# Two-layer backbone with attention and Hyena mixers and a routed expert MLP

A Trainium2 kernel in Tile, and a series of changes to it. Each change is traced through the code, then its result is given.

The kernel runs two layers, each a mixer followed by a mixture of experts, on activations `xT` held with features on partitions. Weight blocks are loaded by DMA, split into high and low F32R parts and multiplied on TensorE, while generators queued in `Background` (attention heads, Hyena channels, modulation vectors, the next layer's `filter`, the `post` sums) are stepped in between by `pump`, `force` and `drain`. In `moe`, router logits become the softmax `aff`, the 32 best tokens per expert become one-hot tiles `S`, and `gather`, `expert` and `scatter` process sixteen experts in groups of four. Rotating SBUF tiles come from tags with fixed slot counts (nine "a16", eight "a4", eight "a2", three "a1", 24 "t") and PSUM tiles from five "b", two "d" and one "m" bank. Tile orders engines and DMAs from the accesses to each tile, and a slot passes to the next tile of its tag only after the last access to the earlier one.

## The inputs

The reference program's inputs, by name, type and shape:

~~~text
x: float32 [1, 256, 1024]
c: float32 [1, 1024]
ctx: float32 [1, 256, 1024]
c_ctx: float32 [1024]
w_mod: float32 [2, 1024, 6144]
b_mod: float32 [2, 6144]
norm1_g: float32 [2, 1024]
norm2_g: float32 [2, 1024]
w_in: float32 [2, 1024, 10752]
diff_lambda: float32 [2, 4, 64]
diff_subln_g: float32 [2, 128]
hy_conv_w: float32 [2, 3, 3072]
hy_conv_b: float32 [2, 3072]
hy_ff_w1: float32 [2, 33, 64]
hy_ff_b1: float32 [2, 64]
hy_ff_w2: float32 [2, 64, 64]
hy_ff_b2: float32 [2, 64]
hy_ff_w3: float32 [2, 64, 2048]
hy_sin_freq: float32 [2, 64]
hy_bias: float32 [2, 1024]
swa_sink: float32 [2, 16]
w_branch: float32 [2, 3, 1024, 1024]
w_out: float32 [2, 1024, 1024]
router_w: float32 [2, 1024, 16]
moe_w1: float32 [2, 16, 1024, 1024]
moe_w3: float32 [2, 16, 1024, 1024]
moe_w2: float32 [2, 16, 1024, 1024]
final_g: float32 [1024]
~~~

## The kernel

This version passes the check below. Parts that the changes do not touch are left out, as marked.

~~~python
import math
from collections import deque
from contextlib import ExitStack
import numpy as np
import concourse.bass as bass
import concourse.tile as tile
from concourse import mybir
from concourse._compat import with_exitstack
F32 = mybir.dt.float32
F32R = mybir.dt.float32r
BF = mybir.dt.bfloat16
I32 = mybir.dt.int32
AF = mybir.ActivationFunctionType
OP = mybir.AluOpType
AX = mybir.AxisListType
D = 1024
KT = 8
T = 256
L = 2
NE = 16
CAP = 32
HD = 64
NH = 8
EPS = 1e-6
WINDOW = 128
GRID_W = 64
D_IN = 10752
O_DQ, O_DK, O_DV, O_HY, O_SQ, O_SK, O_SV, O_GT = 0, 1024, 2048, 3072, 6144, 7168, 7424, 7680
MAGIC = 12582912.0
PI_IN = 3.1415925
SWAP = list(range(16, 32)) + list(range(16))
BUFS = {"a16": 9, "a4": 8, "a2": 8, "a1": 3, "t": 24}
# ... lines 33 to 65 left out
class Arena:
    def __init__(self):
        self.free = []
        self.owed = 0
    def grow(self, slab):
        for i in range(8):
            self.free.append((slab, i))
    def alloc(self, task=None):
        if task is not None:
            task.used += 1
            assert task.used <= task.need
            self.owed -= 1
        slab, i = self.free.pop(0)
        return Slot(self, task, slab, i)
class Slot:
    def __init__(self, arena, task, slab, i):
        self.arena, self.task, self.slab, self.i = arena, task, slab, i
        self.ap = slab[:, i, :]
    def v(self, *shape):
        n = int(np.prod(shape))
        ap = self.ap[:, 0:n]
        if len(shape) == 1:
            return ap
        names = "abcd"[:len(shape)]
        kw = {c: m for c, m in zip(names[1:], shape[1:])}
        return ap.rearrange(f"p ({' '.join(names)}) -> p {' '.join(names)}", **kw)
    def drop(self):
        self.arena.free.append((self.slab, self.i))
        if self.task is not None:
            self.task.used -= 1
            self.arena.owed += 1
class Task:
    def __init__(self, group, gen, need):
        self.group, self.need, self.used = group, need, 0
        self.ready = 0.0
        self.gen = gen(self)
class Background:
    def __init__(self, width=4, rate=0.8):
        self.wait, self.live = deque(), deque()
        self.width, self.rate = width, rate
        self.credit = 0.0
        self.now = 0.0
        self.arena = Arena()
    def add(self, group, gen, need=0):
        self.wait.append(Task(group, gen, need))
    def start(self):
        ar = self.arena
        while self.wait and len(self.live) < self.width and \
                len(ar.free) - ar.owed >= self.wait[0].need:
            t = self.wait.popleft()
            ar.owed += t.need
            t.ready = self.now
            self.live.append(t)
    def step(self, t):
        t0 = self.now
        try:
            t.ready = next(t.gen)
            t.ready = self.now + t.ready
        except StopIteration:
            assert t.used == 0
            self.arena.owed -= t.need
            self.live.remove(t)
        self.credit -= self.now - t0
    def force(self):
        self.start()
        self.step(min(self.live, key=lambda t: t.ready))
    def pump(self, ns):
        self.credit = min(self.credit + ns * self.rate, 3000.0)
        self.start()
        if self.credit > 0:
            for t in self.live:
                if t.ready <= self.now:
                    self.step(t)
                    break
    def slot(self):
        while len(self.arena.free) - self.arena.owed < 1:
            self.force()
        return self.arena.alloc()
    def drain(self, group):
        while any(t.group == group for t in (*self.live, *self.wait)):
            self.force()
class Block:
    def __init__(self, srcs, hl, n, evac, pre=None):
        self.srcs, self.hl, self.n, self.evac, self.pre = srcs, hl, n, evac, pre
class Kernel:
    def __init__(self, ctx, tc, A, out, dbg=None, layers=L, stop=None):
        self.tc, self.nc, self.A, self.out, self.dbg = tc, tc.nc, A, out, dbg or {}
        self.layers, self.stop = layers, stop
        self.cnt = 0
        self.one = ctx.enter_context(tc.tile_pool(name="one", bufs=1))
        self.pool = ctx.enter_context(tc.tile_pool(name="rot", bufs=1))
        self.ps = ctx.enter_context(tc.tile_pool(name="ps", bufs=1, space=bass.MemoryType.PSUM))
        self.dram = ctx.enter_context(tc.tile_pool(name="scr", bufs=1, space=bass.MemoryType.DRAM))
        ctx.enter_context(tc.manual_schedule())
        self.bg = Background()
        self.Y, self.K = {}, {}
        self.flip = 0
    def sb(self, tag, shape, dt=F32, name="w"):
        self.cnt += 1
        return self.pool.tile(shape, dt, name=f"{name}_{self.cnt}", tag=tag, bufs=BUFS[tag])
    def keep(self, shape, dt=F32, name="k"):
        self.cnt += 1
        return self.one.tile(shape, dt, name=f"{name}_{self.cnt}")
    def bank(self, shape, tag="b"):
        self.cnt += 1
        return self.ps.tile(shape, F32, name=f"p_{self.cnt}", tag=tag, bufs={"b": 5, "d": 2, "m": 1}[tag])
    def tiny(self, n, dt=F32):
        return self.sb("t", [128, n], dt, "t")
    def mm(self, out, lhsT, rhs, start, stop, tiles=1):
        n = int(np.prod(out.shape[1:]))
        self.bg.now += max(56.0, n * (1.67 if lhsT.dtype == F32 else 0.42)) / tiles
        self.nc.tensor.matmul(out, lhsT=lhsT, rhs=rhs, start=start, stop=stop, skip_group_check=tiles > 1)
    def mm3(self, out, a, b, start, stop):
        (ah, al), (bh, bl) = a, b
        self.mm(out, ah, bh, start, False)
        self.mm(out, ah, bl, False, False)
        self.mm(out, al, bh, False, stop)
    def tr(self, out, in_):
        n = in_.shape[0]
        self.bg.now += 119.0
        self.nc.tensor.transpose(out, in_, self.ident[:n, :n])
    def acopy(self, out, in_, scale=1.0):
        self.nc.scalar.activation(out, in_, AF.Copy, scale=scale)
    def vcopy(self, out, in_):
        self.nc.vector.tensor_copy(out, in_)
    def copy(self, out, in_):
        self.flip ^= 1
        (self.acopy if self.flip else self.vcopy)(out, in_)
    def tt(self, out, a, b, op, eng=None):
        (eng or self.nc.vector).tensor_tensor(out=out, in0=a, in1=b, op=op)
    def stt(self, out, in0, scalar, in1, op0, op1):
        self.nc.vector.scalar_tensor_tensor(out=out, in0=in0, scalar=scalar, in1=in1, op0=op0, op1=op1)
    def ts(self, out, in0, s1, s2, op0, op1=None, eng=None):
        eng = eng or self.nc.vector
        if op1 is None:
            eng.tensor_scalar(out, in0, s1, None, op0=op0)
        else:
            eng.tensor_scalar(out, in0, s1, s2, op0=op0, op1=op1)
    def split(self, hi, lo, src, eng=None):
        self.acopy(hi, src)
        self.tt(lo, src, hi.bitcast(F32), OP.subtract, eng)
    def dump(self, name, ap):
        if name in self.dbg:
            self.nc.sync.dma_start(self.dbg[name], ap)
    def rsqrt(self, out, ssum, n, inv):
        nc = self.nc
        x = self.tiny(n)
        self.ts(x, ssum, inv, EPS, OP.mult, OP.add)
        sh = self.tiny(n, I32)
        self.ts(sh, x.bitcast(I32), 1, None, OP.logical_shift_right)
        yi = self.tiny(n, I32)
        self.ts(yi, sh, -1.0, 1597463007.0, OP.mult, OP.add)
        xh = self.tiny(n)
        self.ts(xh, x, -0.5, None, OP.mult)
        y = yi.bitcast(F32)
        for i in range(4):
            a = self.tiny(n)
            self.tt(a, y, y, OP.mult)
            self.tt(a, a, xh, OP.mult)
            o = out if i == 3 else self.tiny(n)
            self.stt(o, a, 1.5, y, OP.add, OP.mult)
            y = o
    def setup(self):
# ... lines 229 to 304 left out
        self.spill = self.dram.tile([128, KT, 512], F32, name="spill")
# ... lines 306 to 348 left out
        return rb
    def sq_add(self, pss, x, k, nt):
        sq = self.sb("a2", [128, nt * 128], name="sq")
        self.nc.scalar.activation(sq, x, AF.Square)
        for i in range(nt):
            self.mm(pss[:, i:i + 1], sq[:, i * 128:(i + 1) * 128], self.ones[:, 0:1], k == 0 and i == 0, k == KT - 1 and i == nt - 1)
    def bcast_rows(self, r, nt):
        p = self.bank([128, nt * 128])
        for i in range(nt):
            dg = self.sb("a1", [128, 128], name="dg")
            self.ts(dg, self.ident, r[:, i:i + 1], None, OP.mult)
            self.mm(p[:, i * 128:(i + 1) * 128], self.ones, dg, True, True)
        rb = self.sb("a2", [128, nt * 128], name="rb")
        self.vcopy(rb, p)
        return rb
    def mod_load(self, l, v, k):
        t = self.sb("a4", [128, D], name="wm")
        self.nc.sync.dma_start(t, self.A["w_mod"][l, k * 128:(k + 1) * 128, v * D:(v + 1) * D])
        self.mod_raw[l, v, k] = t
    def mod_vec(self, l, v, nxt=None, pause=True):
        acc = self.bank([128, 256], "m")
        for k in range(KT):
# ... lines 371 to 378 left out
            if pause:
                yield 5000.0
        m = self.sb("a1", [128, 256], name="mrow")
        self.vcopy(m, acc)
        if pause:
            yield 2000.0
        p = self.bank([128, 2, 4, 32])
        for i in range(2):
            self.tr(p[:, i].rearrange("p c j -> p (c j)"), m[:, i * 128:(i + 1) * 128])
        o = self.modc[l][:, v].rearrange("p (c i) s -> p c i s", i=2)
        b = self.prm[l]["bmod"][:, v * 8:(v + 1) * 8].rearrange("p (c i) -> p c i", i=2)
# ... lines 390 to 392 left out
    def mod_G(self, l, v):
        g = self.prm[l]["n1" if v == 1 else "n2"]
        m = self.modc[l][:, v]
        self.stt(m, m, 1.0, g[:, :, None].to_broadcast([128, KT, 2]), OP.add, OP.mult)
    def mod_rest(self):
        vs = [(0, 2), (0, 3), (0, 4), (0, 5), (1, 0), (1, 1), (1, 2), (1, 3), (1, 4), (1, 5)]
        self.mod_load(0, 2, 0)
        yield 3000.0
        for i, (l, v) in enumerate(vs):
            yield from self.mod_vec(l, v, vs[i + 1] if i < len(vs) - 1 else None)
            if v in (1, 4):
                self.mod_G(l, v)
            if (l, v) == (0, 4):
                self.router_prep(0)
            if (l, v) == (1, 4):
                self.router_prep(1)
    def router_prep(self, l):
        if l == 0:
            self.gw, self.cr = {}, {}
        ns = 2 if l < L - 1 else 1
        gw = self.keep([128, ns, KT, NE], name="gw")
        cr = self.keep([128, ns, NE], name="cr")
        p = self.bank([128, ns, NE])
        for s in range(ns):
            self.tt(gw[:, s], self.wr[:, l], self.modc[l][:, 4, :, s:s + 1].to_broadcast([128, KT, NE]), OP.mult)
            for k in range(KT):
                sh = self.sb("a1", [128, 128], name="shb")
                self.ts(sh, self.ones, self.modc[l][:, 3, k, s:s + 1], None, OP.mult)
                self.mm(p[:, s], sh, self.wr[:, l, k, :], k == 0, k == KT - 1)
        self.vcopy(cr, p)
        self.gw[l], self.cr[l] = gw, cr
    def dft_consts(self):
        t = self.sb("a16", [128, 2, 4, 2, 256], F32R, name="dfth")
        for j in range(2):
            raw = self.sb("a4", [128, 2, 2, 256], name="dftr")
            self.nc.scalar.dma_start(raw, self.A["dft"][:, 2 * j:2 * j + 2])
            self.split(t[:, 0, 2 * j:2 * j + 2], t[:, 1, 2 * j:2 * j + 2], raw)
        self.dft = [(t[:, 0, j], t[:, 1, j]) for j in range(4)]
    def sin_layer(self, p, l, j, a, n, z):
        f, b = self.hyc[:, l * 3:l * 3 + 1], self.hyc[:, l * 3 + j:l * 3 + j + 1]
        self.ts(a, p, b, f, OP.add, OP.mult)
        self.ts(n, a, 1.0 / (2.0 * math.pi), MAGIC, OP.mult, OP.add)
        self.ts(n, n, MAGIC, None, OP.subtract)
        c1 = 6.28125
        c2 = float((np.array(2 * math.pi - c1, np.float32).view(np.uint32) & np.uint32(0xFFFFF000)).view(np.float32))
        c3 = 2 * math.pi - c1 - c2
        for c in (c1, c2, c3):
            self.stt(a, n, -c, a, OP.mult, OP.add)
        self.ts(a, a, PI_IN, -PI_IN, OP.min, OP.max)
        self.nc.scalar.activation(z, a, AF.Sin)
    def filter(self, l):
        nc, A = self.nc, self.A
        fs = self.sb("a16", [128, 8, 512], name="fs")
        hs_ = fs.rearrange("p a (b c) -> p (a b) c", b=2)
        def part(i):
            return fs[:, i, :].rearrange("p (a c) -> p a c", a=2)
        emb = hs_[0:33, 10]
        w12 = hs_[0:64, 15, 0:128].rearrange("p (a c) -> p a c", a=2)
        arg, rnd, z = hs_[0:64, 12], hs_[0:64, 13], hs_[0:64, 14]
        W = 256
        w3, dec = part(0)[0:64], part(1)
        def load(c0):
            nc.sync.dma_start(w3, A["hy_ff_w3"][l].rearrange("f (d c) -> f d c", d=2)[:, :, c0:c0 + W])
            nc.sync.dma_start(dec, A["dec"].rearrange("(a p) c -> p a c", p=128)[:, :, c0:c0 + W])
        nc.sync.dma_start(emb, A["emb"])
        nc.sync.dma_start(w12[0:33, 0], A["hy_ff_w1"][l])
        nc.sync.dma_start(w12[:, 1], A["hy_ff_w2"][l])
        load(0)
        yield 3000.0
        p = self.bank([128, 256])
        self.mm(p[0:64], w12[0:33, 0], emb, True, True)
        self.sin_layer(p[0:64], l, 1, arg, rnd, z)
        yield 7000.0
        p = self.bank([128, 256])
        self.mm(p[0:64], w12[:, 1], z, True, True)
        self.sin_layer(p[0:64], l, 2, arg, rnd, z)
        yield 7000.0
        K = self.sb("a16", [128, 2, 2, D], name="K")
        for hf in range(D // W):
            c0 = hf * W
            h = [part(2), part(3)]
            for tt in range(2):
                for d in range(2):
                    p = self.bank([128, W])
                    self.mm(p, z[:, tt * 128:(tt + 1) * 128], w3[:, d, :], True, True)
                    self.tt(h[d][:, tt, :], p, dec[:, tt, :], OP.mult)
                yield 3000.0
            pn = self.bank([128, W])
            for i, (d, tt) in enumerate(((0, 0), (0, 1), (1, 0), (1, 1))):
                ab = hs_[:, 12 if i % 2 else 15]
                nc.scalar.activation(ab, h[d][:, tt, :], AF.Abs)
                self.mm(pn, self.ones, ab, i == 0, i == 3)
                if i % 2:
                    yield 2000.0
            rn = hs_[:, 13]
            if c0 + W < D:
                load(c0 + W)
            self.ts(rn, pn, EPS, None, OP.add)
            nc.vector.reciprocal(rn, rn)
            for j, op in enumerate((OP.add, OP.subtract)):
                hs = part(4 + j)
                if j == 0:
                    nc.vector.memset(h[1][0:1, 0, :], 0.0)
                self.tt(hs, h[0], h[1], op)
                hh = self.sb("a2", [128, 2, W], F32R, name="hh")
                hl = self.sb("a2", [128, 2, W], F32R, name="hl")
                self.split(hh, hl, hs)
                yield 3000.0
                dh, dl = self.dft[j]
                for ft in range(2):
                    p = self.bank([128, W])
                    for tt in range(2):
                        sl = slice(ft * 128, (ft + 1) * 128)
                        self.mm3(p, (dh[:, tt, sl], dl[:, tt, sl]), (hh[:, tt], hl[:, tt]), tt == 0, tt == 1)
                    self.tt(K[:, j, ft, c0:c0 + W], p, rn, OP.mult)
                    yield 0.0
        self.K[l] = K
    def make_h(self, rb, l, nt=512):
        hi = self.sb("a16", [128, KT, nt], F32R, name="hhi")
        lo = self.sb("a16", [128, KT, nt], F32R, name="hlo")
        m = self.modc[l]
        for k in range(KT):
            x = self.sb("a2", [128, nt], name="hx")
            self.tt(x, self.xT[:, k, :], rb, OP.mult)
            for s in range(2):
                v = x[:, s * 256:(s + 1) * 256]
                self.nc.scalar.activation(v, v, AF.Identity, bias=m[:, 0, k, s:s + 1], scale=m[:, 1, k, s:s + 1])
            self.split(hi[:, k, :], lo[:, k, :], x, self.nc.gpsimd if k % 2 else None)
        self.h = (hi, lo)
    def load_block(self, b):
        b.raw = self.sb("a4", [128, KT, 128], name="wraw")
        for (p, k, c), src in b.srcs:
            self.nc.sync.dma_start(b.raw[p, k, c], src)
    def split_block(self, b):
        b.wh = self.sb("a4", [128, KT, 128], F32R, name="wh")
        b.wl = self.sb("a4", [128, KT, 128], F32R, name="wl")
        self.split(b.wh, b.wl, b.raw, self.nc.gpsimd)
        b.raw = None
    def prefetch(self, bl, depth=3):
        for b in bl[:depth]:
            self.load_block(b)
        return depth
    def run_blocks(self, bl, nl, ahead=2):
        ns = 0
# ... lines 537 to 554 left out
    def rope(self, raw, n=256):
        v = raw[:, 0:n]
        sh = self.sb("a1", [128, n], name="sh")
        self.nc.vector.stream_shuffle(sh, v, mask=SWAP)
        self.tt(sh, sh, self.ropes, OP.mult, self.nc.gpsimd)
        self.tt(v, v, self.ropec, OP.mult)
        self.tt(v, v, sh, OP.add)
    def turn(self, w, task):
        n = w.n
        p = self.bank([128, n, 128])
        for i in range(n):
            self.tr(p[:, i], w.ap[:, i * 128:(i + 1) * 128])
        w.drop()
        o = self.bg.arena.alloc(task)
        o.n = n
        self.copy(o.v(n, 128), p)
        return o
    def diff_task(self, l, h, q, k, vr, nq):
        return lambda task: self.diff_gen(task, l, h, q, k, vr, nq)
    def diff_gen(self, task, l, h, q, k, vr, nq):
        nc = self.nc
        ar = self.bg.arena
# ... lines 577 to 607 left out
        def pv(t, w):
            n, wt = w.n, w.v(w.n, 128)
            p = self.bank([128, 128])
            for i in range(n):
                self.mm(p, wt[:, i], vt[:, 4 - n + i], i == 0, i == n - 1)
            w.drop()
            self.vcopy(y[:, t], p)
            jk = self.sb("a1", [128, 128], name="jk")
            nc.scalar.activation(jk, y[:, t], AF.Square, accum_out=ss[:, t:t + 1])
# ... lines 617 to 650 left out
    def swa_task(self, l, g, m, q, k, t, last):
        return lambda task: self.swa_gen(task, l, g, m, q, k, t, last)
    def swa_gen(self, task, l, g, m, q, k, t, last):
# ... lines 654 to 656 left out
        W = []
# ... lines 658 to 697 left out
    def conv(self, l, p, ci, ns):
        w, b = self.prm[l]["cw"], self.prm[l]["cb"]
        pv = p.rearrange("p (s t) -> p s t", s=ns)
        sl = self.bg.slot()
        u = sl.v(ns, 256)
        self.nc.scalar.activation(u, pv, AF.Identity, bias=b[:, ci:ci + 1], scale=w[:, 1, ci:ci + 1])
        self.stt(u[:, :, 1:], pv[:, :, :-1], w[:, 0, ci:ci + 1], u[:, :, 1:], OP.mult, OP.add)
        self.stt(u[:, :, :-1], pv[:, :, 1:], w[:, 2, ci:ci + 1], u[:, :, :-1], OP.mult, OP.add)
        return sl
    def hyena_task(self, l, c, u3, ns):
        return lambda task: self.hyena_gen(task, l, c, u3, ns)
    def hyena_gen(self, task, l, c, u3, ns):
# ... lines 710 to 725 left out
        U = []
# ... lines 727 to 734 left out
        K = self.K[l]
# ... lines 736 to 764 left out
    def mixer(self, l):
# ... lines 766 to 773 left out
        def H():
            return self.h
        def add(srcs, hl, n, evac, pre=None):
            bl.append(Block(srcs, hl, n, evac, pre))
        def cols(w, c0, n=128):
            return [((slice(0, 128), slice(0, KT), slice(0, n)), w.rearrange("(k p) n -> p k n", p=128)[:, :, c0:c0 + n])]
        def newY(b):
            def f():
                self.Y[l, b] = self.sb("a16", [128, KT, nt], name="Y")
            return f
        def ev_q(key, n, scale):
            def f(p):
                r = self.bg.slot()
                self.acopy(r.ap[:, 0:n], p, scale=scale)
                self.rope(r.ap)
                st[key] = r
            return f
        def pre_hy():
            self.bg.drain("filter")
            newY(1)()
        def pre_diff():
            newY(0)()
            for _ in range(2):
                self.bg.arena.grow(self.sb("a16", [128, 8, 512], name="arena"))
        def hyena_in():
            for c in range(KT):
                for j in range(3):
                    def ev_c(p, c=c, j=j):
                        st["u", j] = self.conv(l, p, j * 8 + c, ns)
                        if j == 2:
                            self.bg.add("hy", self.hyena_task(l, c, [st.pop(("u", i)) for i in range(3)], ns), 4)
                    add(cols(win, O_HY + j * D + c * 128), H, nt, ev_c, pre_hy if c == 0 and j == 0 else None)
        def diff_in():
            for h in range(NH):
                def ev_v(p, h=h):
                    vr = self.bg.slot()
                    self.acopy(vr.ap, p)
                    self.bg.add("diff", self.diff_task(l, h, st.pop("q"), st.pop("k"), vr, nq), 4)
                add(cols(win, O_DQ + h * 128), H, nt, ev_q("q", nt, 0.125), pre_diff if h == 0 else None)
                add(cols(win, O_DK + h * 128), H, 512, ev_q("k", 512, 1.0))
                add(cols(win, O_DV + h * 128), H, 512, ev_v)
        def branch(b, first, group):
            def pre():
                self.bg.drain(group)
                if full:
                    self.yb = tuple(self.sb("a16", [128, KT, nt], F32R, name="yb") for _ in range(2))
                else:
                    t = self.sb("a16", [128, 2, KT, nt], F32R, name="yb")
                    self.yb = (t[:, 0], t[:, 1])
                y = self.Y.pop((l, b))
                for k in range(KT):
                    self.split(self.yb[0][:, k], self.yb[1][:, k], y[:, k], nc.gpsimd if k % 2 else None)
            for j in range(KT):
                def ev_g(p):
                    g = self.bg.slot()
                    nc.scalar.activation(g.ap[:, 0:nt], p, AF.Tanh, scale=0.5)
                    st["g"] = g
# ... lines 831 to 851 left out
        def swa_in():
            for j in range(2):
                def ev_sv(p, j=j):
                    if j == 0:
                        self.svt = [self.sb("a2", [128, 4, 128], name="svt") for _ in range(2)]
                    vr = self.bg.slot()
                    self.acopy(vr.ap, p)
                    q = self.bank([128, 4, 128])
                    for i in range(4):
                        self.tr(q[:, i], vr.ap[:, i * 128:(i + 1) * 128])
                    vr.drop()
                    self.vcopy(self.svt[j], q)
                add(cols(win, O_SV + j * 128), H, 512, ev_sv)
            for g in range(2):
                def ev_sk(p, g=g):
                    r = self.sb("a2", [128, 512], name="sk")
                    self.acopy(r, p)
                    self.rope(r)
                    st["sk", g] = r
                add(cols(win, O_SK + g * 128), H, 512, ev_sk, newY(2) if g == 0 else None)
                for m in range(4):
                    def ev_s(p, g=g, m=m):
                        ev_q("sq", nt, 0.125)(p)
                        q = st.pop("sq")
                        for t in range(nq):
                            self.bg.add("swa", self.swa_task(l, g, m, q, st["sk", g], t, t == nq - 1), 2)
                    add([((slice(0, 128), slice(0, KT), slice(hh * 64, hh * 64 + 64)),
                          cols(win, O_SQ + (g * 8 + hh * 4 + m) * 64, 64)[0][1]) for hh in range(2)], H, nt, ev_s)
        diff_in()
        hyena_in()
# ... lines 882 to 885 left out
        def pre_out():
            if full:
                self.xT = self.sb("a16", [128, KT, 512], name="xT")
                nc.gpsimd.dma_start(self.xT, self.spill)
                self.mg = tuple(self.sb("a16", [128, KT, nt], F32R, name="mg") for _ in range(2))
            else:
                t = self.sb("a16", [128, 2, KT, nt], F32R, name="mg")
                self.mg = (t[:, 0], t[:, 1])
            for k in range(KT):
                hi, lo, m = self.mg[0][:, k], self.mg[1][:, k], self.merged[:, k]
                self.acopy(hi, m, scale=0.5)
                self.stt(lo, m, 0.5, hi.bitcast(F32), OP.mult, OP.subtract)
            self.bg.drain("mod")
            assert not self.bg.live and not self.bg.wait
            self.bg.arena = Arena()
            self.pss = self.bank([128, 4], "m")
            self.plg = self.bank([128, 256])
        for j in range(KT):
            def ev_o(p, j=j):
                for s in range(ns):
                    sl = slice(s * 256, s * 256 + 256)
                    self.stt(self.xT[:, j, sl], p[:, sl], self.modc[l][:, 2, j, s:s + 1], self.xT[:, j, sl], OP.mult, OP.add)
                self.bg.add("post", lambda task, j=j: self.post(l, j, ns))
            add(cols(A["w_out"][l], j * 128), lambda: self.mg, nt, ev_o, pre_out if j == 0 else None)
        return bl
    def post(self, l, k, ns):
        sq = self.sb("a2", [128, ns * 256], name="sq")
        self.nc.scalar.activation(sq, self.xT[:, k, 0:ns * 256], AF.Square)
        yield 2500.0
        for s in range(ns):
            self.mm(self.plg[32 * s:32 * s + NE], self.gw[l][:, s, k], self.xT[:, k, s * 256:(s + 1) * 256],
                    k == 0, k == KT - 1, ns + 1)
        n = 2 * ns
        for i in range(n):
            self.mm(self.pss[:, i:i + 1], sq[:, i * 128:(i + 1) * 128], self.ones[:, 0:1], k == 0 and i == 0,
                    k == KT - 1 and i == n - 1)
        yield 0.0
    def moe(self, l):
        nc, A = self.nc, self.A
        nq = 4 if l < L - 1 else 2
        ns = nq // 2
        M = 32 * ns
        NC = 128 // M
        N = D // NC
        nf = N // 128
        mod = self.modc[l]
        chunks = []
        for e in range(NE):
            for n in ("moe_w1", "moe_w3", "moe_w2"):
                for hf in range(2):
                    chunks.append(A[n][l, e].rearrange("(k p) n -> p k n", p=128)[:, hf * 4:hf * 4 + 4, :])
        self.mw = []
        self.mused = 0
        def fill(room):
            while len(self.mw) < min(len(chunks), self.mused + room):
                t = self.sb("a16", [128, 4, D], name="mw")
                nc.sync.dma_start(t, chunks[len(self.mw)])
                self.mw.append(t)
        def body():
            self.bg.drain("post")
            xT = self.xT
            r = self.tiny(nq)
            self.rsqrt(r, self.pss[:, 0:nq], nq, 1.0 / D)
            lg = self.sb("a1", [128, 256], name="lg")
            for s in range(ns):
                self.vcopy(lg[32 * s:32 * s + NE], self.plg[32 * s:32 * s + NE])
            pl = [self.bank([128, 2, NE]) for _ in range(ns)]
            for s in range(ns):
                for i in range(2):
                    z = slice(32 * s, 32 * s + NE)
                    nc.tensor.transpose(pl[s][:, i], lg[z, i * 128:(i + 1) * 128], self.ident[z, z])
            aff = self.sb("a1", [128, 2, ns, NE], name="aff")
            for t in range(nq):
                self.stt(aff[:, t % 2, t // 2], pl[t // 2][:, t % 2], r[:, t:t + 1], self.cr[l][:, t // 2], OP.mult, OP.add)
            mx = self.tiny(nq)
            m3 = mx.rearrange("p (i s) -> p i s", i=2)
            nc.vector.reduce_max(m3, aff, axis=AX.X)
            mb = m3[:, :, :, None].to_broadcast([128, 2, ns, NE])
            self.tt(aff, aff, mb, OP.subtract)
            nc.scalar.activation(aff, aff, AF.Exp)
            nc.vector.reduce_sum(m3, aff, axis=AX.X)
            nc.vector.reciprocal(mx, mx)
            self.tt(aff, aff, mb, OP.mult)
            xr = [self.sb("a16", [128, nq, D], F32R, name="xr") for _ in range(2)] if l < L - 1 else None
            if xr is None:
                x2 = self.sb("a16", [128, 2, nq, D], F32R, name="xr")
                xr = [x2[:, 0], x2[:, 1]]
            todo = [(t, hf) for t in range(nq) for hf in range(2)]
            def xrow():
                t, hf = todo.pop(0)
                p = self.bank([128, 4, 128])
                for k in range(4):
                    self.tr(p[:, k], xT[:, hf * 4 + k, t * 128:(t + 1) * 128])
                pf = p.rearrange("p a b -> p (a b)")
                o = slice(hf * 512, hf * 512 + 512)
                f = self.sb("a2", [128, 512], name="xf")
                self.acopy(f, pf, scale=r[:, t:t + 1])
                self.split(xr[0][:, t, o], xr[1][:, t, o], f, nc.gpsimd)
            xrow()
            xrow()
            E2 = ns * NE
            p = self.bank([128, 256])
            for i in range(2):
                self.tr(p[0:E2, i * 128:(i + 1) * 128], aff[:, i].rearrange("p s e -> p (s e)"))
            wk = self.sb("a1", [E2, 256], name="wk")
            self.vcopy(wk, p[0:E2])
            for _ in range(4):
                m8 = self.tiny(8)
                nc.vector.max(m8[0:E2], wk)
                w2 = self.sb("a1", [E2, 256], name="wk")
                nc.vector.match_replace(w2, m8[0:E2], wk, -1.0)
                wk = w2
            for _ in range(min(4, len(todo))):
                xrow()
            mk = self.sb("a1", [E2, 256], name="mk")
            self.ts(mk, wk, 0.0, None, OP.is_lt)
            p = self.bank([128, 2, E2])
            for i in range(2):
                self.tr(p[:, i], mk[:, i * 128:(i + 1) * 128])
            mt = self.sb("a1", [128, 2, E2], name="mt")
            mb16 = self.sb("a1", [128, 2, E2], BF, name="mb")
            self.vcopy(mt, p)
            self.vcopy(mb16, p)
            p = self.bank([128, 2, E2])
            self.mm(p[:, 0], self.tri, mb16[:, 0], True, True)
            self.mm(p[:, 1], self.onesb, mb16[:, 0], True, False)
            self.mm(p[:, 1], self.tri, mb16[:, 1], False, True)
            self.stt(mt, p, 1.0, mt, OP.add, OP.mult)
            while todo:
                xrow()
            S = [self.sb("a4", [128, 2, 512], F32R, name="S") for _ in range(ns)]
            xg, sgt, yS = {}, {}, {}
            def select(g):
                for s in range(ns):
                    for i in range(2):
                        o = S[s][:, i, g * 128:(g + 1) * 128].rearrange("p (e c) -> p e c", e=4)
                        self.tt(o, self.iota1[:, None, :].to_broadcast([128, 4, CAP]),
                                mt[:, i, s * NE + g * 4:s * NE + g * 4 + 4, None].to_broadcast([128, 4, CAP]), OP.is_equal)
            def gather(g):
                xg[g] = [self.sb("a4", [128, 4, 4, M], name="xg") for _ in range(2)]
                for k2 in range(4):
                    p = self.bank([128, 2, ns, 128])
                    for kk in range(2):
                        k = k2 * 2 + kk
                        for s in range(ns):
                            for i in range(2):
                                for h in range(2):
                                    self.mm(p[:, kk, s], xr[h][:, s * 2 + i, k * 128:(k + 1) * 128],
                                            S[s][:, i, g * 128:(g + 1) * 128], i == 0 and h == 0, i == 1 and h == 1)
                    for kk in range(2):
                        k = k2 * 2 + kk
                        for s in range(ns):
                            o = xg[g][k // 4][:, k % 4, :, s * 32:s * 32 + 32]
                            v = p[:, kk, s].rearrange("p (e c) -> p e c", e=4)
                            if s == 0:
                                nc.scalar.activation(o, v, AF.Identity, bias=mod[:, 3, k, s:s + 1], scale=mod[:, 4, k, s:s + 1])
                            else:
                                self.ts(o, v, mod[:, 4, k, s:s + 1], mod[:, 3, k, s:s + 1], OP.mult, OP.add)
            def back(g):
                p = self.bank([128, nq, 128])
                for s in range(ns):
                    for i in range(2):
                        sg = self.sb("a1", [128, 4, CAP], name="sg")
                        self.tt(sg, S[s][:, i, g * 128:(g + 1) * 128].bitcast(F32).rearrange("p (e c) -> p e c", e=4),
                                aff[:, i, s, g * 4:g * 4 + 4, None].to_broadcast([128, 4, CAP]), OP.mult)
                        self.tr(p[:, s * 2 + i], sg.rearrange("p e c -> p (e c)"))
                sgt[g] = self.sb("a2", [128, nq, 128], name="sgt")
                self.vcopy(sgt[g], p)
            def prod(out, st, ws):
                for k in range(KT):
                    t0 = self.bg.now
                    w = ws[k // 4]
                    for c in range(NC):
                        self.mm(out[c * M:(c + 1) * M, :], st(k), w[:, k % 4, c * N:(c + 1) * N], k == 0, k == KT - 1, NC)
                    if k % 4 == 3:
                        self.mused += 1
                        fill(room)
                    self.bg.pump((self.bg.now - t0) * 0.25)
            def expert(e):
                g, j = divmod(e, 4)
                if j == 0:
                    yS[g] = [self.sb("a4", [128, D], name="yS") for _ in range(ns)]
                st = lambda k: xg[g][k // 4][:, k % 4, j, :]
                w = self.mw[6 * e:6 * e + 6]
                a = self.bank([128, N])
                prod(a, st, w[0:2])
                s1 = self.sb("a2", [128, N], name="s1")
                nc.scalar.activation(s1, a, AF.Silu)
                b = self.bank([128, N])
                w = self.mw[6 * e:6 * e + 6]
                prod(b, st, w[2:4])
                self.tt(s1, s1, b, OP.mult)
                p = self.bank([128, nf, 128])
                for f in range(nf):
                    self.tr(p[:, f], s1[:, f * 128:(f + 1) * 128])
                aT = self.sb("a2", [128, nf, 128], name="aT")
                self.vcopy(aT, p)
                y = self.bank([128, N], "d")
                w = self.mw[6 * e:6 * e + 6]
                prod(y, lambda k: aT[:, k % nf, (k // nf) * M:(k // nf + 1) * M], w[4:6])
                for c in range(NC):
                    for s in range(ns):
                        self.copy(yS[g][s][j * 32:(j + 1) * 32, c * N:(c + 1) * N], y[c * M + s * 32:c * M + s * 32 + 32, :])
            def scatter(g):
                for k in range(KT):
                    p = self.bank([128, ns, 256], "d")
                    for s in range(ns):
                        self.mm(p[:, s], yS[g][s][:, k * 128:(k + 1) * 128],
                                sgt[g][:, 2 * s:2 * s + 2].rearrange("p i t -> p (i t)"), True, True)
                        sl = slice(s * 256, s * 256 + 256)
                        self.stt(xT[:, k, sl], p[:, s], mod[:, 5, k, s:s + 1], xT[:, k, sl], OP.mult, OP.add)
                    if g == 3:
                        self.sq_add(self.pss, xT[:, k, 0:nq * 128], k, nq)
            room = 6
            fill(room)
            select(0)
            gather(0)
            back(0)
            for g in range(1, 4):
                select(g)
            for e in range(NE):
                if e == NE - 1:
                    self.pss = self.bank([128, 4], "m")
                expert(e)
                g, j = divmod(e, 4)
                if j == 2 and g < 3:
                    gather(g + 1)
                    back(g + 1)
                if j == 3:
                    scatter(g)
                if l < L - 1 and e == 1:
                    room = 3
                if l < L - 1 and e == 3:
                    self.dft_consts()
                    self.bg.add("filter", lambda task: self.filter(l + 1))
                if e == NE - 3:
                    self.bg.drain("filter")
                    room = 5
        return fill, body
    def norm_next(self, l, nl):
        r = self.tiny(4)
        self.rsqrt(r, self.pss, 4, 1.0 / D)
        return self.bcast_rows(r, 4)
    def final(self):
        nc = self.nc
        r = self.tiny(2)
        self.rsqrt(r, self.pss[:, 0:2], 2, 1.0 / D)
        for k in range(KT):
            v = self.xT[:, k, 0:256]
            self.acopy(v, v, scale=self.prm[0]["fin"][:, k:k + 1])
        for t in range(2):
            for hf in range(2):
                p = self.bank([128, 512])
                for k in range(4):
                    self.tr(p[:, k * 128:(k + 1) * 128], self.xT[:, hf * 4 + k, t * 128:(t + 1) * 128])
                o = self.sb("a2", [128, 512], name="o")
                if hf:
                    self.acopy(o, p, scale=r[:, t:t + 1])
                else:
                    self.ts(o, p, r[:, t:t + 1], None, OP.mult)
                nc.sync.dma_start(self.out[0, t * 128:(t + 1) * 128, hf * 512:(hf + 1) * 512], o)
    def run(self):
        self.mod_raw = {}
# ... lines 1149 to 1151 left out
        self.make_h(rb, 0)
        self.bg.add("mod", lambda task: self.mod_rest())
        for l in range(L):
            fill, body = self.moe(l)
            last = bl[-KT]
            ev = last.evac
            def first(p, ev=ev, fill=fill):
                ev(p)
                fill(4)
            last.evac = first
            self.run_blocks(bl, nl)
# ... lines 1163 to 1170 left out
def backbone(ctx, tc, A, out):
    Kernel(ctx, tc, A, out).run()
_INS = ["x", "c", "ctx", "c_ctx", "w_mod", "b_mod", "norm1_g", "norm2_g", "w_in", "diff_lambda", "diff_subln_g",
        "hy_conv_w", "hy_conv_b", "hy_ff_w1", "hy_ff_b1", "hy_ff_w2", "hy_ff_b2", "hy_ff_w3", "hy_sin_freq",
        "hy_bias", "swa_sink", "w_branch", "w_out", "router_w", "moe_w1", "moe_w3", "moe_w2", "final_g"]
def kernel(**inputs):
# ... lines 1177 to 1180 left out
    for name, a in [(n, inputs[n]) for n in _INS] + list(constants().items()):
        a = np.ascontiguousarray(a)
        arrays[f"in_{name}_dram"] = a
        A[name] = nc.dram_tensor(f"in_{name}_dram", a.shape, mybir.dt.from_np(a.dtype), kind="ExternalInput").ap()
    out = nc.dram_tensor("out_0_dram", (1, T, D), F32, kind="ExternalOutput").ap()
# ... lines 1186 to 1190 left out
~~~

## The check

Each version is built for the chip and then run in the instruction-level simulator with its race detector on. The run must end, and the outputs must be finite and agree with the reference within bounds. A version can fail by a data race (a PSUM bank conflict among them), a semaphore race, a deadlock, NaN or inf, wrong values, a read of memory that it has not written, or a refusal by the build. The simulator fills memory that was never written with NaN and refuses most reads of bytes that still belong to an earlier tile. Tile gives a tile its slot at its first write; tiles of one tag take their slots in the order in which the code first writes them, while other ready work may be reordered; a deadlock over slots is found when the kernel is built.

## Change 1, to the kernel above

~~~diff
--- before.py
+++ after.py
@@ -949,14 +949,14 @@
             lg = self.sb("a1", [128, 256], name="lg")
             for s in range(ns):
                 self.vcopy(lg[32 * s:32 * s + NE], self.plg[32 * s:32 * s + NE])
-            pl = [self.bank([128, 2, NE]) for _ in range(ns)]
-            for s in range(ns):
-                for i in range(2):
+            p = self.bank([128, 2, ns, NE])
+            for i in range(2):
+                for s in range(ns):
                     z = slice(32 * s, 32 * s + NE)
-                    nc.tensor.transpose(pl[s][:, i], lg[z, i * 128:(i + 1) * 128], self.ident[z, z])
+                    nc.tensor.transpose(p[:, i, s], lg[z, i * 128:(i + 1) * 128], self.ident[z, z])
             aff = self.sb("a1", [128, 2, ns, NE], name="aff")
             for t in range(nq):
-                self.stt(aff[:, t % 2, t // 2], pl[t // 2][:, t % 2], r[:, t:t + 1], self.cr[l][:, t // 2], OP.mult, OP.add)
+                self.stt(aff[:, t % 2, t // 2], p[:, t % 2, t // 2], r[:, t:t + 1], self.cr[l][:, t // 2], OP.mult, OP.add)
             mx = self.tiny(nq)
             m3 = mx.rearrange("p (i s) -> p i s", i=2)
             nc.vector.reduce_max(m3, aff, axis=AX.X)
~~~

The change replaces the list `pl`, one PSUM bank per `s`, by a single bank `p` that takes all the router-logit transposes, and reverses the order of the loops over `s` and `i`. Two things are to be checked: whether each `stt` into `aff` reads the part of `p` that holds its token block, and whether transposes that read `lg` from different 32-row groups may write one bank.

The `stt` for block `t` reads `p[:, t % 2, t // 2]`. The transposes write `p[:, i, s]` from `lg[z, i * 128:(i + 1) * 128]`, and block `t` is half `i = t % 2` of `s = t // 2`. With `ns` = 2 the four targets are disjoint runs of 16 columns, so each `stt` reads its own block.

`z = slice(32 * s, 32 * s + NE)` places the contraction on partitions 0-15 for `s` = 0 and 32-47 for `s` = 1, which are two row tiles of the PE array. Both write all 128 partitions of the one bank `p`. In layer 0 the inner loop over `s` issues them back to back. The second waits for the `vcopy` that fills its rows of `lg`, and that copy waits for no transpose. Only issue order on one engine stands between the pair.

The Trainium skill's page "PSUM — Partial Sum Buffer" says that different row tiles cannot access one bank at the same time and that software must synchronise them. The writes of `p[:, 0, 0]` and `p[:, 0, 1]`, 16 columns each, are unordered and race.

Verdict: it fails with a data race.

Result: the version failed with a data race.

~~~text
PsumBankConflict: PSUM bank conflict (core 0): PE WRITE(p_1677_8812) and the earlier PE WRITE(p_1677_8812) both use PSUM bank 0, partitions 0-31, and nothing orders them: the earlier instruction is PE instruction #4757 and engine PE is only synchronized with PE instructions through #4756. PSUM collision: two Tensor Engine matmuls from different row tiles (stationary operands at SBUF partitions 0 and 32, tiling mode 32x128) write the same PSUM bank quadrant (partitions 0-127 and 0-127) without ordering. The PE array runs different row tiles of one tiling mode concurrently; on trn2 this is NRT error 1004 (PSUM_COLLISION) at 4 or more fp32 columns per matmul and silently wrong sums at 1-2 columns. Order the two with a semaphore wait, or put them on different banks. (neuron-cc's scheduler fences such pairs, in a pass concourse does not run; Tile serializes the accesses to each PSUM bank.)
[cut]
~~~

## Change 2, to the kernel above

~~~diff
--- before.py
+++ after.py
@@ -479,7 +479,7 @@
                 yield 3000.0
             pn = self.bank([128, W])
             for i, (d, tt) in enumerate(((0, 0), (0, 1), (1, 0), (1, 1))):
-                ab = hs_[:, 12 if i % 2 else 15]
+                ab = self.sb("a1", [128, W], name="ab")
                 nc.scalar.activation(ab, h[d][:, tt, :], AF.Abs)
                 self.mm(pn, self.ones, ab, i == 0, i == 3)
                 if i % 2:
~~~

The change takes `ab`, which holds the absolute values in `filter`, from the rotating "a1" tag instead of from two parts of `fs`. Two things are to be checked: whether the three "a1" slots serve each new `ab` beside the "a1" tiles that `moe` holds while `filter` runs, and whether each `ab` stays intact until its matmul into `pn` has read it.

`filter` for the next layer is queued at `e == 3` and drained at `e == NE - 3`. Before the expert loop, `select(0)` to `select(3)` have been issued, so `lg`, `wk`, `mk`, `mb16` and `mt` have had their last reads. Of the "a1" tiles, `moe` keeps `aff`, which `back` reads up to `e` = 10, and each `sg`, which `back` writes and transposes with no pump in between. `ab` is the only "a1" tile of `filter`. One slot of three stays with `aff`, and two turn over among tiles whose readers are issued before the next tile's first write. No `ab` waits for anything issued after it. The run of `filter` for layer 0 starts in lines left out; of the printed generators only `mod_vec` keeps an "a1" tile, `mrow`, over a yield, so two slots turn over there too.

Each of the four rounds calls `self.sb` for a fresh `[128, W]` tile, 256 fp32 columns like `lg`. The activation fills it, the next line `self.mm(pn, self.ones, ab, i == 0, i == 3)` reads it, and `yield 2000.0` comes only after that. A slot changes hands after the tile's last access, so a later write waits for the matmul. `pn` sums the same four absolute values from start to stop.

Verdict: it passes the check.

Result: the version passed the check.

## Change 3, on top of change 2

~~~diff
--- before.py
+++ after.py
@@ -428,8 +428,10 @@
             self.nc.scalar.dma_start(raw, self.A["dft"][:, 2 * j:2 * j + 2])
             self.split(t[:, 0, 2 * j:2 * j + 2], t[:, 1, 2 * j:2 * j + 2], raw)
         self.dft = [(t[:, 0, j], t[:, 1, j]) for j in range(4)]
-    def sin_layer(self, p, l, j, a, n, z):
+    def sin_layer(self, p, l, j):
         f, b = self.hyc[:, l * 3:l * 3 + 1], self.hyc[:, l * 3 + j:l * 3 + j + 1]
+        a = self.sb("a1", [64, 256], name="arg")
+        n = self.sb("a1", [64, 256], name="rn")
         self.ts(a, p, b, f, OP.add, OP.mult)
         self.ts(n, a, 1.0 / (2.0 * math.pi), MAGIC, OP.mult, OP.add)
         self.ts(n, n, MAGIC, None, OP.subtract)
@@ -439,37 +441,35 @@
         for c in (c1, c2, c3):
             self.stt(a, n, -c, a, OP.mult, OP.add)
         self.ts(a, a, PI_IN, -PI_IN, OP.min, OP.max)
+        z = self.sb("a1", [64, 256], name="z")
         self.nc.scalar.activation(z, a, AF.Sin)
+        return z
     def filter(self, l):
         nc, A = self.nc, self.A
-        fs = self.sb("a16", [128, 8, 512], name="fs")
-        hs_ = fs.rearrange("p a (b c) -> p (a b) c", b=2)
-        def part(i):
-            return fs[:, i, :].rearrange("p (a c) -> p a c", a=2)
-        emb = hs_[0:33, 10]
-        w12 = hs_[0:64, 15, 0:128].rearrange("p (a c) -> p a c", a=2)
-        arg, rnd, z = hs_[0:64, 12], hs_[0:64, 13], hs_[0:64, 14]
-        W = 256
-        w3, dec = part(0)[0:64], part(1)
-        def load(c0):
-            nc.sync.dma_start(w3, A["hy_ff_w3"][l].rearrange("f (d c) -> f d c", d=2)[:, :, c0:c0 + W])
-            nc.sync.dma_start(dec, A["dec"].rearrange("(a p) c -> p a c", p=128)[:, :, c0:c0 + W])
-        nc.sync.dma_start(emb, A["emb"])
-        nc.sync.dma_start(w12[0:33, 0], A["hy_ff_w1"][l])
-        nc.sync.dma_start(w12[:, 1], A["hy_ff_w2"][l])
-        load(0)
-        yield 3000.0
+        emb = self.sb("a1", [33, 256], name="emb")
+        nc.scalar.dma_start(emb, A["emb"])
+        w12 = self.sb("a1", [64, 2, 64], name="w12")
+        nc.scalar.dma_start(w12[0:33, 0], A["hy_ff_w1"][l])
+        nc.scalar.dma_start(w12[:, 1], A["hy_ff_w2"][l])
         p = self.bank([128, 256])
         self.mm(p[0:64], w12[0:33, 0], emb, True, True)
-        self.sin_layer(p[0:64], l, 1, arg, rnd, z)
+        z = self.sin_layer(p[0:64], l, 1)
         yield 7000.0
         p = self.bank([128, 256])
         self.mm(p[0:64], w12[:, 1], z, True, True)
-        self.sin_layer(p[0:64], l, 2, arg, rnd, z)
+        z = self.sin_layer(p[0:64], l, 2)
         yield 7000.0
         K = self.sb("a16", [128, 2, 2, D], name="K")
+        W = 256
+        fs = self.sb("a16", [128, 8, 512], name="fs")
+        def part(i):
+            return fs[:, i, :].rearrange("p (a c) -> p a c", a=2)
         for hf in range(D // W):
             c0 = hf * W
+            w3 = part(0)[0:64]
+            nc.scalar.dma_start(w3, A["hy_ff_w3"][l].rearrange("f (d c) -> f d c", d=2)[:, :, c0:c0 + W])
+            dec = part(1)
+            nc.scalar.dma_start(dec, A["dec"].rearrange("(a p) c -> p a c", p=128)[:, :, c0:c0 + W])
             h = [part(2), part(3)]
             for tt in range(2):
                 for d in range(2):
@@ -484,9 +484,7 @@
                 self.mm(pn, self.ones, ab, i == 0, i == 3)
                 if i % 2:
                     yield 2000.0
-            rn = hs_[:, 13]
-            if c0 + W < D:
-                load(c0 + W)
+            rn = self.sb("a1", [128, W], name="rn")
             self.ts(rn, pn, EPS, None, OP.add)
             nc.vector.reciprocal(rn, rn)
             for j, op in enumerate((OP.add, OP.subtract)):
@@ -942,21 +940,20 @@
                 nc.sync.dma_start(t, chunks[len(self.mw)])
                 self.mw.append(t)
         def body():
-            self.bg.drain("post")
             xT = self.xT
             r = self.tiny(nq)
             self.rsqrt(r, self.pss[:, 0:nq], nq, 1.0 / D)
             lg = self.sb("a1", [128, 256], name="lg")
             for s in range(ns):
                 self.vcopy(lg[32 * s:32 * s + NE], self.plg[32 * s:32 * s + NE])
-            pl = [self.bank([128, 2, NE]) for _ in range(ns)]
-            for s in range(ns):
-                for i in range(2):
+            p = self.bank([128, 2, ns, NE])
+            for i in range(2):
+                for s in range(ns):
                     z = slice(32 * s, 32 * s + NE)
-                    nc.tensor.transpose(pl[s][:, i], lg[z, i * 128:(i + 1) * 128], self.ident[z, z])
+                    nc.tensor.transpose(p[:, i, s], lg[z, i * 128:(i + 1) * 128], self.ident[z, z])
             aff = self.sb("a1", [128, 2, ns, NE], name="aff")
             for t in range(nq):
-                self.stt(aff[:, t % 2, t // 2], pl[t // 2][:, t % 2], r[:, t:t + 1], self.cr[l][:, t // 2], OP.mult, OP.add)
+                self.stt(aff[:, t % 2, t // 2], p[:, t % 2, t // 2], r[:, t:t + 1], self.cr[l][:, t // 2], OP.mult, OP.add)
             mx = self.tiny(nq)
             m3 = mx.rearrange("p (i s) -> p i s", i=2)
             nc.vector.reduce_max(m3, aff, axis=AX.X)
~~~

The change gives the small operands of `filter` their own "a1" tiles, moves its loads to the scalar queue, puts the logit transposes into one bank `p`, and removes `self.bg.drain("post")` from `body`. Two things are to be checked: whether every `post` task has been issued before `body` reads `self.pss` and `self.plg`, and whether three "a1" slots hold all tiles live while `filter` runs beside `aff`.

`ev_o` queues eight `post` tasks, and each issues its matmuls in a second step, after `yield 2500.0`. The eighth carries the `k == KT - 1` stop flags. `body` now reads `self.pss` in `rsqrt` without stepping the background first, so nothing in it places that read behind the stop matmuls. The single bank `p` is another fault: row groups 0 and 32 of `lg` write it back to back. Both concern instructions that execute; slots are settled earlier, when the kernel is built.

Tag "a1" has 3 slots. `aff` keeps one until `back(3)` at `e` = 10. `filter`, queued at `e == 3`, is stepped by the pump in `prod` from expert 4 on, and `emb` and `w12` take the other two. The first matmul frees `emb`, and `a` in `sin_layer` takes that slot.

Now `n` needs a slot. `a` is read until the `AF.Sin` activation, behind the `stt` lines that read `n`. `w12[:, 1]` feeds the second matmul, which needs that `z`. `aff` is next read by a `back` whose `sg` is first written after `n`. All three holders wait for `n`, so the circle closes.

Verdict: it deadlocks.

Result: the version deadlocked.

~~~text
DeadlockException: Deadlock detected!
Tile rn_1834_9556 (needed by I-9558, InstTensorScalarPtr from kernel.py::203) is waiting for a slot of tag 'a1' of pool 'rot' (bufs=3); all of that tag's slots are held by aff_1706_8839, arg_1833_9555, w12_1831_9550.
If the tiles on a line above must be live at the same time, raise bufs= for their tag or give some of them another tag.
  line 1183, in kernel: with tile.TileContext(nc) as tc:
~~~

## Change 4, to the kernel above

~~~diff
--- before.py
+++ after.py
@@ -905,21 +905,9 @@
                 for s in range(ns):
                     sl = slice(s * 256, s * 256 + 256)
                     self.stt(self.xT[:, j, sl], p[:, sl], self.modc[l][:, 2, j, s:s + 1], self.xT[:, j, sl], OP.mult, OP.add)
-                self.bg.add("post", lambda task, j=j: self.post(l, j, ns))
+                self.sq_add(self.pss, self.xT[:, j, 0:nt], j, nq)
             add(cols(A["w_out"][l], j * 128), lambda: self.mg, nt, ev_o, pre_out if j == 0 else None)
         return bl
-    def post(self, l, k, ns):
-        sq = self.sb("a2", [128, ns * 256], name="sq")
-        self.nc.scalar.activation(sq, self.xT[:, k, 0:ns * 256], AF.Square)
-        yield 2500.0
-        for s in range(ns):
-            self.mm(self.plg[32 * s:32 * s + NE], self.gw[l][:, s, k], self.xT[:, k, s * 256:(s + 1) * 256],
-                    k == 0, k == KT - 1, ns + 1)
-        n = 2 * ns
-        for i in range(n):
-            self.mm(self.pss[:, i:i + 1], sq[:, i * 128:(i + 1) * 128], self.ones[:, 0:1], k == 0 and i == 0,
-                    k == KT - 1 and i == n - 1)
-        yield 0.0
     def moe(self, l):
         nc, A = self.nc, self.A
         nq = 4 if l < L - 1 else 2
@@ -942,21 +930,16 @@
                 nc.sync.dma_start(t, chunks[len(self.mw)])
                 self.mw.append(t)
         def body():
-            self.bg.drain("post")
             xT = self.xT
             r = self.tiny(nq)
             self.rsqrt(r, self.pss[:, 0:nq], nq, 1.0 / D)
-            lg = self.sb("a1", [128, 256], name="lg")
-            for s in range(ns):
-                self.vcopy(lg[32 * s:32 * s + NE], self.plg[32 * s:32 * s + NE])
-            pl = [self.bank([128, 2, NE]) for _ in range(ns)]
-            for s in range(ns):
-                for i in range(2):
-                    z = slice(32 * s, 32 * s + NE)
-                    nc.tensor.transpose(pl[s][:, i], lg[z, i * 128:(i + 1) * 128], self.ident[z, z])
+            p = self.bank([128, nq, NE])
+            for t in range(nq):
+                for k in range(KT):
+                    self.mm(p[:, t], xT[:, k, t * 128:(t + 1) * 128], self.gw[l][:, t // 2, k], k == 0, k == KT - 1)
             aff = self.sb("a1", [128, 2, ns, NE], name="aff")
             for t in range(nq):
-                self.stt(aff[:, t % 2, t // 2], pl[t // 2][:, t % 2], r[:, t:t + 1], self.cr[l][:, t // 2], OP.mult, OP.add)
+                self.stt(aff[:, t % 2, t // 2], p[:, t], r[:, t:t + 1], self.cr[l][:, t // 2], OP.mult, OP.add)
             mx = self.tiny(nq)
             m3 = mx.rearrange("p (i s) -> p i s", i=2)
             nc.vector.reduce_max(m3, aff, axis=AX.X)
~~~

The change removes `post`, adds each block's squares to `self.pss` through `sq_add` in `ev_o`, and computes the router logits in `body` by matmuls of `xT` with `self.gw`. Two things are to be checked: whether the sums in `self.pss` stay intact across the matmuls issued between `sq_add` calls, and whether each `p[:, t]` keeps its complete logits, tokens on partitions, while later groups start in that bank.

`self.pss` is the only "m" bank, taken in `pre_out` after `self.bg.drain("mod")`, so `acc` of `mod_vec` no longer uses it. `sq_add` starts only at `k == 0 and i == 0` and stops at the last column of `k` = 7. The Trainium skill's page "PSUM — Partial Sum Buffer" says that a start clears the written bits of its own bank and no data. Column 0 is overwritten, the other columns find clear bits and overwrite, and rounds 1 to 7 add. The `w_out` matmuls in between write other banks. All eight `sq_add` calls sit in `ev_o` itself, so the stop is issued before `rsqrt` reads. `self.plg` is never written and takes no slot.

In `body`, each matmul has 128 tokens of `xT` as `lhsT` and `self.gw[l][:, t // 2, k]` as `rhs`, which gives tokens on partitions and 16 columns. The loop over `k` is the inner one, so `p[:, t]` has had its eight matmuls before group `t + 1` starts. That start clears bits, leaves the finished columns' data, and nothing adds to them again. Each `stt` pairs `p[:, t]` with `r[:, t:t + 1]` and `self.cr[l][:, t // 2]`.

Verdict: it passes the check.

Result: the version passed the check.

## Change 5, to the kernel above

~~~diff
--- before.py
+++ after.py
@@ -966,6 +966,12 @@
             nc.vector.reduce_sum(m3, aff, axis=AX.X)
             nc.vector.reciprocal(mx, mx)
             self.tt(aff, aff, mb, OP.mult)
+            E2 = ns * NE
+            p = self.bank([128, 256])
+            for i in range(2):
+                self.tr(p[0:E2, i * 128:(i + 1) * 128], aff[:, i].rearrange("p s e -> p (s e)"))
+            wk = self.sb("a1", [E2, 256], name="wk")
+            self.vcopy(wk, p[0:E2])
             xr = [self.sb("a16", [128, nq, D], F32R, name="xr") for _ in range(2)] if l < L - 1 else None
             if xr is None:
                 x2 = self.sb("a16", [128, 2, nq, D], F32R, name="xr")
@@ -978,17 +984,8 @@
                     self.tr(p[:, k], xT[:, hf * 4 + k, t * 128:(t + 1) * 128])
                 pf = p.rearrange("p a b -> p (a b)")
                 o = slice(hf * 512, hf * 512 + 512)
-                f = self.sb("a2", [128, 512], name="xf")
-                self.acopy(f, pf, scale=r[:, t:t + 1])
-                self.split(xr[0][:, t, o], xr[1][:, t, o], f, nc.gpsimd)
-            xrow()
-            xrow()
-            E2 = ns * NE
-            p = self.bank([128, 256])
-            for i in range(2):
-                self.tr(p[0:E2, i * 128:(i + 1) * 128], aff[:, i].rearrange("p s e -> p (s e)"))
-            wk = self.sb("a1", [E2, 256], name="wk")
-            self.vcopy(wk, p[0:E2])
+                self.acopy(xr[0][:, t, o], pf, scale=r[:, t:t + 1])
+                self.stt(xr[1][:, t, o], pf, r[:, t:t + 1], xr[0][:, t, o].bitcast(F32), OP.mult, OP.subtract)
             for _ in range(4):
                 m8 = self.tiny(8)
                 nc.vector.max(m8[0:E2], wk)
~~~

The change moves the transposes of `aff` and the copy into `wk` ahead of the `xr` work, drops the first two `xrow` calls, and forms both halves of `xr` straight from PSUM. Two things are to be checked: whether `xr[1]` equals the scaled row minus the rounded `xr[0]`, and whether every entry of `todo` is still processed before `gather` reads `xr`.

`acopy` writes `xr[0][:, t, o]` as `pf` times `r[:, t:t + 1]`, rounded to F32R. The `stt` forms the same fp32 product of `pf` and `r[:, t:t + 1]` and subtracts `xr[0][:, t, o].bitcast(F32)`, which is the scaled row minus its rounded part. It runs on VectorE, which can read PSUM, and `pf` is its only PSUM tensor. ScalarE and VectorE both read this bank, and the Trainium skill's page "PSUM — Partial Sum Buffer" forbids that at the same time. The `stt` needs the output of `acopy`, so its read follows.

`todo` has `nq * 2` entries: 8 in layer 0 and 4 in layer 1. `range(min(4, len(todo)))` takes 4, and `while todo:` takes the other 4 or none, before `S` is created and `gather(0)` is called. All `nq` blocks and both halves are written.

The moved lines read `aff` after its last `tt`. `xrow` uses no "a1" tile, so the order `lg`, `aff`, `wk` in that tag is kept, and `p` inside `xrow` is a local name.

Verdict: it passes the check.

Result: the version passed the check.

## Change 6, to the kernel above

~~~diff
--- before.py
+++ after.py
@@ -1060,7 +1060,6 @@
                     if k % 4 == 3:
                         self.mused += 1
                         fill(room)
-                    self.bg.pump((self.bg.now - t0) * 0.25)
             def expert(e):
                 g, j = divmod(e, 4)
                 if j == 0:
@@ -1096,8 +1095,7 @@
                         self.stt(xT[:, k, sl], p[:, s], mod[:, 5, k, s:s + 1], xT[:, k, sl], OP.mult, OP.add)
                     if g == 3:
                         self.sq_add(self.pss, xT[:, k, 0:nq * 128], k, nq)
-            room = 6
-            fill(room)
+            room = 5
             select(0)
             gather(0)
             back(0)
@@ -1111,16 +1109,18 @@
                 if j == 2 and g < 3:
                     gather(g + 1)
                     back(g + 1)
+                    if g == 2:
+                        if l < L - 1:
+                            self.dft_consts()
+                            self.bg.add("filter", lambda task: self.filter(l + 1))
+                        else:
+                            room = 7
                 if j == 3:
                     scatter(g)
-                if l < L - 1 and e == 1:
-                    room = 3
-                if l < L - 1 and e == 3:
-                    self.dft_consts()
-                    self.bg.add("filter", lambda task: self.filter(l + 1))
-                if e == NE - 3:
+                for _ in range(3):
+                    self.bg.pump(2000.0)
+                if e == NE - 2:
                     self.bg.drain("filter")
-                    room = 5
         return fill, body
     def norm_next(self, l, nl):
         r = self.tiny(4)
~~~

The change starts `dft_consts` and `filter` after the last `gather`, pumps the background three times per expert instead of within `prod`, drops the opening `fill(room)`, and sets new values of `room`. Two things are to be checked: whether nine "a16" slots hold `xT`, the `mw` chunks, the `dft` tile, `fs` and `K` together, and whether `self.mw` holds each chunk before `prod` reads it.

In layer 0 `xT` takes one "a16" slot and `xr` two. `fill(room)` follows `self.mused += 1`, so chunks with reads still to issue number at most `room` = 5, eight slots in all. `gather(3)` at `e` = 10 issues the last reads of `xr` before `dft_consts` and `filter` are reached. Then `xT`, five chunks, the `dft` tile, `fs` and `K` make 1 + 5 + 1 + 1 + 1 = 9. `pre_out` asserts that no background task is left, so the older `K` has no reader. Both `raw` tiles in "a4" take the slots of `S`, last read in `back(3)`, beside four `xg` and two `yS`: 8 of 8. In layer 1, `xT`, one `xr` slot and `room = 7` make 9.

`first` calls `fill(4)`, so expert 0 finds chunks 0 and 1 for its first product. That product raises `self.mused` to 2 and the list to 7; the slice is taken again, and chunks 2 and 3 are there. The third product starts with 9 and needs 6. Later products start with at least five chunks ahead, or all that remain, and need two.

Verdict: it passes the check.

Result: the version passed the check.
